# A change to a kernel

A Trainium2 kernel in Tile. Each change is traced through the code before it is run; then its result is given, and at the end why.

## The inputs

From the reference program:

~~~python
D_MODEL = 1024
BATCH = 1
SEQ = 1024
DEPTH = 1
GRID_W = 64
CTX_LEN = 256
EPS = 1e-6
GLA_HEADS = 4
GLA_DK = 64
GLA_DV = 128
GLA_QK = GLA_HEADS * GLA_DK
GLA_V = GLA_HEADS * GLA_DV
GLA_RANK = 16
GLA_TAU = 16.0
GLA_CHUNK = 64
FNET_GROUPS = 4
FNET_GD = 64
FNET_W = FNET_GROUPS * FNET_GD
RG_HEADS = 4
RG_HD = 64
RG_W = RG_HEADS * RG_HD
RG_C = 8.0
CONV_W = 4
CONV_LEFT = 1
MIX_W = GLA_V + FNET_W + RG_W
D_FF = -(-8 * D_MODEL // (3 * 256)) * 256
OFF_K = GLA_QK
OFF_V = OFF_K + GLA_QK
OFF_DEC = OFF_V + GLA_V
OFF_OG = OFF_DEC + 2 * GLA_RANK
OFF_F = OFF_OG + GLA_V
OFF_RX = OFF_F + FNET_W
OFF_RG = OFF_RX + RG_W
N_IN = OFF_RG + RG_W
IN_SPLITS = (OFF_K, OFF_V, OFF_DEC, OFF_OG, OFF_F, OFF_RX, OFF_RG)
kernel_name = 'hybrid_gla_fnet_rglru_prefix_dit'
_drawn_inputs = setup_inputs
def setup_inputs(seed: int = 0) -> dict:
    key = jax.random.key(seed)
    ks = jax.random.split(key, 26)
    D = D_MODEL
    def nrm(k, shape, s):
        return jax.random.normal(k, shape, jnp.float32) * s
    u = jax.random.uniform(ks[19], (DEPTH, 2, RG_W), jnp.float32, 0.9, 0.999)
    p = u ** (1.0 / RG_C)
    rg_lam = jnp.log(p) - jnp.log1p(-p)
    return {
        'x': nrm(ks[0], (BATCH, SEQ, D), 1.0),
        'c': nrm(ks[1], (BATCH, D), 1.0),
        'ctx': nrm(ks[2], (BATCH, CTX_LEN, D), 1.0),
        'c_ctx': nrm(ks[3], (D,), 1.0),
        'w_ada': nrm(ks[4], (DEPTH, D, 6 * D), D ** -0.5),
        'b_ada': nrm(ks[5], (DEPTH, 6 * D), 0.01),
        'g_pre_mix': 1.0 + nrm(ks[6], (DEPTH, D), 0.05),
        'g_post_mix': 1.0 + nrm(ks[7], (DEPTH, D), 0.05),
        'g_pre_ffn': 1.0 + nrm(ks[8], (DEPTH, D), 0.05),
        'g_post_ffn': 1.0 + nrm(ks[9], (DEPTH, D), 0.05),
        'w_in': nrm(ks[10], (DEPTH, D, N_IN), D ** -0.5),
        'w_dec': nrm(ks[11], (DEPTH, 2, GLA_RANK, GLA_QK), GLA_RANK ** -0.5),
        'b_dec': nrm(ks[12], (DEPTH, 2, GLA_QK), 0.1),
        'g_gla': 1.0 + nrm(ks[13], (DEPTH, GLA_DV), 0.05),
        'w_conv': nrm(ks[14], (DEPTH, CONV_W, RG_W), CONV_W ** -0.5),
        'b_conv': nrm(ks[15], (DEPTH, RG_W), 0.01),
        'w_rg_a': nrm(ks[16], (DEPTH, 2, RG_HEADS, RG_HD, RG_HD), RG_HD ** -0.5),
        'b_rg_a': nrm(ks[17], (DEPTH, 2, RG_W), 0.01),
        'w_rg_x': nrm(ks[18], (DEPTH, 2, RG_HEADS, RG_HD, RG_HD), RG_HD ** -0.5),
        'b_rg_x': nrm(ks[20], (DEPTH, 2, RG_W), 0.01),
        'rg_lam': rg_lam,
        'w_out': nrm(ks[21], (DEPTH, MIX_W, D), MIX_W ** -0.5),
        'w_ffn_gate': nrm(ks[22], (DEPTH, D, D_FF), D ** -0.5),
        'w_ffn_up': nrm(ks[23], (DEPTH, D, D_FF), D ** -0.5),
        'w_ffn_down': nrm(ks[24], (DEPTH, D_FF, D), D_FF ** -0.5),
    }
def setup_inputs(seed=0):
    import zlib
    import numpy as np
    out = dict(_drawn_inputs(seed))
    spreads = {}
    factors = {'ctx': 2.971,
     'b_ada': 2.997,
     'b_dec': 6.745,
     'g_gla': 8.0,
     'b_conv': 5.612,
     'b_rg_a': 64.0,
     'b_rg_x': 64.0}
    for name, (base, spread) in spreads.items():
        noise = np.random.default_rng([zlib.crc32(name.encode()), seed]).standard_normal(out[name].shape)
        drawn = base * np.exp(spread * noise) if base else spread * noise
        out[name] = jnp.asarray(drawn.astype(out[name].dtype))
    for name, factor in factors.items():
        out[name] = (out[name] * factor).astype(out[name].dtype)
    return out
~~~

## The kernel

This version passes the check below. Parts that the changes do not touch are left out, as marked.

~~~python
import math
from contextlib import ExitStack
import numpy as np
import concourse.bass as bass
import concourse.tile as tile
from concourse import mybir
from concourse._compat import with_exitstack
F32 = mybir.dt.float32
F32R = mybir.dt.float32r
I32 = mybir.dt.int32
AF = mybir.ActivationFunctionType
ALU = mybir.AluOpType
P = 128
D = 1024
T = 1024
TC = 256
KB = D // P
EPS = 1e-6
DFF = 2816
NFF = DFF // P
TB = T // P
C_Q, C_K, C_V, C_DEC, C_OG, C_F, C_RX, C_RG = 0, 256, 512, 1024, 1056, 1568, 1824, 2080
S_C, S_CC, S_GPM, S_BSH, S_BSC, S_BDEC, S_WCONV, S_BCONV = 0, 8, 16, 24, 32, 40, 44, 52
S_BRA, S_BRX, S_LAM, S_GGLA, S_N = 54, 58, 62, 66, 67
NPG = 43
NHP = 12
@with_exitstack
def tile_trunk(ctx: ExitStack, tc: tile.TileContext, A: dict):
    nc = tc.nc
    V, S, G, PE = nc.vector, nc.scalar, nc.gpsimd, nc.tensor
    pool = ctx.enter_context(tc.tile_pool(name="sb", bufs=1))
    psum = ctx.enter_context(tc.tile_pool(name="ps", bufs=1, space=bass.MemoryType.PSUM))
    dram = ctx.enter_context(tc.tile_pool(name="dr", bufs=1, space=bass.MemoryType.DRAM))
    names = {"pg": set(), "hp": set()}
    def pg(shape=(P, 1024), dt=F32, name="pg"):
        t = pool.tile(list(shape), dt, tag="pg", bufs=NPG, name=name)
        names["pg"].add(t.name)
        return t
    def hp(shape=(P, 512), dt=F32, name="hp"):
        t = pool.tile(list(shape), dt, tag="hp", bufs=NHP, name=name)
        names["hp"].add(t.name)
        return t
    def sm(name, n=1, bufs=24):
        return pool.tile([P, n], F32, tag=f"sm{n}", bufs=bufs, name=name)
    def mm(name="mm"):
        return psum.tile([P, 512], F32, tag="mm", bufs=4, name=name)
    def aux(name="aux"):
        return psum.tile([P, 512], F32, tag="aux", bufs=4, name=name)
    def load(dst, src):
        return nc.sync.dma_start(dst, src)
    DATA = mybir.DependencyInfo(mybir.DependencyClass.NoSync, mybir.DependencyReason.DATA)
    tabled = []
    def act(*a, **k):
        i = S.activation(*a, **k)
        if tabled:
            tc.add_manual_dep(i.ins, tabled[-1].ins.name, DATA, reason="table order")
        tabled.append(i)
        return i
    def mm3(out, lh, ll, rh, rl, start, stop):
        i = PE.matmul(out, lh, rh, start=start, stop=False)
        PE.matmul(out, lh, rl, start=False, stop=False)
        PE.matmul(out, ll, rh, start=False, stop=stop)
        return i
    def split(raw, shape, name="w", eng=None):
        hi = pg(shape, F32R, name + "_hi")
        lo = pg(shape, F32R, name + "_lo")
        S.copy(hi, raw)
        (eng or V).tensor_sub(lo, raw, hi.bitcast(F32))
        return hi, lo
    def fl(ap, d):
        return ap[:, ::-1] if d else ap
    sml = pool.tile([P, S_N], F32, name="sml")
    load(sml, A["smalls"])
    cm = pool.tile([P, 6, P], F32, name="cm")
    ident, wmask, Cd, Sd, ones = (cm[:, i, :] for i in range(5))
    sel = cm[:, 5, 0:8]
# ... lines 77 to 83 left out
    def rstd(ss, n, name="rs", cols=1):
        t = sm(name + "t", cols)
        V.tensor_scalar(t, ss, 1.0 / n, EPS, op0=ALU.mult, op1=ALU.add)
        r = sm(name, cols)
        G.tensor_tensor(out=r, in0=t, in1=mhalf.to_broadcast([P, cols]), op=ALU.pow)
        return r
    s32 = pool.tile([P, KB, 32], F32, name="s32")
# ... lines 91 to 100 left out
    NS = 9
# ... lines 102 to 105 left out
    V.tensor_mul(sp, sp, w_)
    V.tensor_scalar(y_, lam, -1.0, 0.0, op0=ALU.mult, op1=ALU.max)
    V.tensor_add(sp, sp, y_)
    sp2, sm4 = sm("sp2", 4), sm("sm4", 4)
    V.tensor_scalar_mul(sp2, sp, 2.0)
    V.tensor_scalar_mul(sm4, sp, -4.0)
    ada_ps = mm("ada_ps")
    def ada_k(k):
        for i in range(2):
            raw = pg(name="ada_raw")
            load(raw, A["w_ada"][k * P:(k + 1) * P, i * D:(i + 1) * D])
            for j in range(2):
                q = 32 * (2 * i + j)
                PE.matmul(ada_ps[q:q + 32, :], s32[:, k, :], raw[:, j * 512:(j + 1) * 512], start=k == 0, stop=k == KB - 1)
    Acol = pool.tile([P, KB, 2], F32, name="Acol")
    Bcol = pool.tile([P, KB, 2], F32, name="Bcol")
    def row_block(src, r0):
        xb = pg(name="xb")
        load(xb, src[r0:r0 + P, :])
        return xb
    def norm(xb):
        junk = pool.tile([P, 1024], mybir.dt.bfloat16, tag="junk", bufs=1, name="junk")
        ss = sm("ss")
        S.activation(junk, xb, AF.Square, accum_out=ss)
        r = rstd(ss, D)
        V.tensor_scalar_mul(xb, xb, r)
    def transposed(blocks):
        n = len(blocks) * P
        per = 512 // n
        for k0 in range(0, KB, per):
            ps = aux("xT_ps")
            for i in range(per):
                for j, xb in enumerate(blocks):
                    PE.transpose(ps[:, i * n + j * P:i * n + (j + 1) * P], xb[:, (k0 + i) * P:(k0 + i + 1) * P], ident)
            for i in range(per):
                yield k0 + i, ps[:, i * n:(i + 1) * n]
    def modulate(kps, which, hi_of, lo_of):
        for kk, ps in kps:
            f = hp((P, ps.shape[1]), name="xT")
            S.activation(f, ps, AF.Identity, bias=Bcol[:, kk, which:which + 1], scale=Acol[:, kk, which:which + 1])
            V.tensor_copy(hi_of(kk), f)
            V.tensor_sub(lo_of(kk), f, hi_of(kk).bitcast(F32))
    ada_k(0)
    ada_k(1)
    load(cm, A["cmat"])
    cb = [row_block(A["ctx"], i * P) for i in range(2)]
    for k in range(2, KB):
        ada_k(k)
    for xb in cb:
        norm(xb)
    cT = list(transposed(cb))
    ada_sb = hp(name="ada_sb")
    S.copy(ada_sb, ada_ps)
    pc = mm("ada_pc")[:, 0:32].rearrange("p (m j i) -> p m j i", j=4, i=2)
    for m in range(4):
        PE.matmul(pc[:, m], ada_sb[:, m * P:(m + 1) * P], sel, start=True, stop=True)
    pcv = pc.rearrange("p m j i -> p j m i")
    def col8(c0):
        return sml[:, c0:c0 + 8].rearrange("p (j m) -> p j m", j=2).unsqueeze(3).to_broadcast([P, 2, 4, 2])
    Av, Bv = (t.rearrange("p (j m) i -> p j m i", j=2) for t in (Acol, Bcol))
    V.tensor_add(Av, pcv[:, 2:4], col8(S_BSC))
    V.scalar_tensor_tensor(Av, Av, 1.0, col8(S_GPM), op0=ALU.add, op1=ALU.mult)
    V.tensor_add(Bv, pcv[:, 0:2], col8(S_BSH))
    def w_T(c0, n=P):
        raw = pg((P, KB, n), name="wraw")
        load(raw, A["w_in"][:, c0:c0 + n].rearrange("(k p) n -> p k n", p=P))
        return split(raw, (P, KB, n))
    def z_c(w, ev):
        hi, lo = w
        ps = mm("zc")[:, 0:TC]
        for k in range(KB):
            mm3(ps, hi[:, k, :], lo[:, k, :], hc[0][k // 4][:, k % 4, :], hc[1][k // 4][:, k % 4, :], k == 0, k == KB - 1)
        ev(ps)
    def z_T(w, ev, halves=(0, 1)):
        hi, lo = w
        for h in halves:
            ps = mm("z")
            for k in range(KB):
                mm3(ps, hi[:, k, :], lo[:, k, :], hl[0][h][k // 2][:, k % 2, :], hl[1][h][k // 2][:, k % 2, :], k == 0, k == KB - 1)
            ev(ps, h)
    def w_N_load(cols):
        n = sum(w for _, w in cols)
        per = 1024 // n
        raws = []
        for k0 in range(0, KB, per):
            kn = min(per, KB - k0)
            raw = pg((P, kn, n), name="wraw")
            o = 0
            for c0, w in cols:
                load(raw[:, :, o:o + w], A["w_in"][k0 * P:(k0 + kn) * P, c0:c0 + w].rearrange("(k p) n -> p k n", p=P))
                o += w
            raws.append(raw)
        return raws
    def w_N_split(raws, eng=None):
        out = []
        for raw in raws:
            hi, lo = split(raw, raw.shape, eng=eng)
            out += [(hi[:, k, :], lo[:, k, :]) for k in range(raw.shape[1])]
        return out
    def w_N(cols):
        return w_N_split(w_N_load(cols))
    def z_N(w, n, ev, blocks, c=False):
        ps, i = None, 0
        for m in blocks:
            if i == 0:
                ps = mm("zn")
            o = ps[:, i * n:(i + 1) * n]
            for k in range(KB):
                if c:
                    lh, ll = (hc[s][k // 4][:, k % 4, m * P:(m + 1) * P] for s in range(2))
                else:
                    lh, ll = (hl[s][m // 4][k // 2][:, k % 2, (m % 4) * P:(m % 4 + 1) * P] for s in range(2))
                mm3(o, lh, ll, w[k][0], w[k][1], k == 0, k == KB - 1)
            i += 1
            if n > 256 or i == 2:
                ev(ps[:, 0:i * n].rearrange("p (i n) -> p i n", i=i), m - i + 1)
                i = 0
    w_v = [w_N_split(w_N_load([(C_V, 256), (C_DEC, 32)]), G)]
    xb0 = [row_block(A["x"], i * P) for i in range(2)]
    hc = [[pg((P, 4, TC), F32R, f"hc{s}{i}") for i in range(2)] for s in range(2)]
    for t in hc[0] + hc[1]:
        names["pg"].discard(t.name)
    modulate(cT, 1, lambda kk: hc[0][kk // 4][:, kk % 4, :], lambda kk: hc[1][kk // 4][:, kk % 4, :])
    w_k = [w_T(C_K)]
    xb0 += [row_block(A["x"], i * P) for i in range(2, 4)]
    wdec = hp(name="wdec")
    load(wdec, A["wdec"])
    w_k.append(w_T(C_K + P))
    w_rx = [w_T(C_RX)]
    for xb in xb0:
        norm(xb)
    hl = [[[pg((P, 2, 512), F32R, name=f"hl{s}{h}") for _ in range(4)] for h in range(2)] for s in range(2)]
    zdec = pg(name="zdec")
    G.memset(zdec, 0.0)
    zdec_c = hp((P, TC), name="zdec_c")
    G.memset(zdec_c, 0.0)
    vN = [[None] * 2 for _ in range(2)]
    vNc = [hp((P, 2, 256), name="vNc") for _ in range(2)]
    zdt = hp((P, TB, 32), name="zdt")
    def z_v0(blocks, c=False):
        def ev(ps, m):
            S.copy(vNc[0][:, m, :] if c else vN[0][m // 4][:, m % 4, :], ps[:, 0, 0:256])
            V.tensor_copy(zdt[:, m, :], ps[:, 0, 256:288])
        z_N(w_v[0], 288, ev, blocks, c)
        tp = aux("dec_tr")
        for i, m in enumerate(blocks):
            PE.transpose(tp[0:32, i * P:(i + 1) * P], zdt[:, m, :], ident)
        n = len(blocks) * P
        V.tensor_copy(zdec_c[0:32, :] if c else zdec[0:32, blocks[0] * P:blocks[0] * P + n], tp[0:32, 0:n])
    def z_v1(blocks, c=False):
        z_N(w_v[1], 256, lambda ps, m: S.copy(vNc[1] if c else vN[1][m // 4][:, m % 4:m % 4 + 2, :], ps), blocks, c)
    z_v0([0, 1], True)
    cx = pg((P, 4, TC), name="cx")
    kTc, uTc = cx[:, 0:2, :], cx[:, 2:4, :]
    z_c(w_k[0], lambda ps: S.copy(kTc[:, 0, :], ps))
    z_c(w_k[1], lambda ps: S.copy(kTc[:, 1, :], ps))
    w_rx.append(w_T(C_RX + P))
    def conv(ps, o, blk, n, L):
        zx = hp(name="zx")
        S.copy(zx[:, 0:n], ps)
        z = zx[:, 0:n].rearrange("p (r l) -> p r l", l=L)
        o = o.rearrange("p (r l) -> p r l", l=L)
        w = [sml[:, S_WCONV + 2 * j + blk:][:, 0:1] for j in range(4)]
        S.activation(o, ps.rearrange("p (r l) -> p r l", l=L), AF.Identity, scale=w[1], bias=sml[:, S_BCONV + blk:][:, 0:1])
        V.scalar_tensor_tensor(o[:, :, 1:], z[:, :, :L - 1], w[0], o[:, :, 1:], op0=ALU.mult, op1=ALU.add)
        V.scalar_tensor_tensor(o[:, :, :L - 1], z[:, :, 1:], w[2], o[:, :, :L - 1], op0=ALU.mult, op1=ALU.add)
        V.scalar_tensor_tensor(o[:, :, :L - 2], z[:, :, 2:], w[3], o[:, :, :L - 2], op0=ALU.mult, op1=ALU.add)
    def mod_half(h, xb):
        modulate(transposed(xb), 0, lambda kk: hl[0][h][kk // 2][:, kk % 2, :], lambda kk: hl[1][h][kk // 2][:, kk % 2, :])
    mod_half(0, xb0)
    xb1 = [row_block(A["x"], i * P) for i in range(4, 8)]
    for xb in xb1:
        norm(xb)
    for blk in range(2):
        z_c(w_rx[blk], lambda ps: conv(ps, uTc[:, blk, :], blk, TC, TC))
    kT = [pg(name="kT") for _ in range(2)]
    uT = [pg(name="uT") for _ in range(2)]
    def z_k(p, h):
        z_T(w_k[p], lambda ps, h: S.copy(kT[p][:, h * 512:(h + 1) * 512], ps), (h,))
    def z_rx(blk, h):
        z_T(w_rx[blk], lambda ps, h: conv(ps, uT[blk][:, h * 512:(h + 1) * 512], blk, 512, 64), (h,))
    la_c = pg((P, 2, 2, TC), name="la_c")
    la = [[pg(name="la") for d in range(2)] for p in range(2)]
    def decays(items):
        todo = []
        for dst, zd, p, d, w in items:
            ps = aux("dec_ps")
            PE.matmul(ps[:, 0:w], wdec[:, d * 256 + p * P:d * 256 + (p + 1) * P], zd[:, 0:w], start=True, stop=True)
            bias = sml[:, S_BDEC + 2 * d + p:][:, 0:1]
            e = hp(name="la_e")[:, 0:w]
            S.activation(e, ps[:, 0:w], AF.Abs, bias=bias)
            V.tensor_scalar(dst, ps[:, 0:w], bias, 0.0, op0=ALU.add, op1=ALU.min)
            act(e, e, AF.Exp, scale=-1.0)
            todo.append((e, dst))
        for e, dst in todo:
            act(e, e, AF.Ln, bias=1.0)
            V.tensor_sub(dst, dst, e)
    def decays_l(h):
        decays([(la[p][d][:, h * 512:(h + 1) * 512], zdec[:, h * 512:(h + 1) * 512], p, d, 512) for p in range(2) for d in range(2)])
    s_ctx = [[None] * 2 for _ in range(2)]
    sc = hp((P, 4, P), name="s_ctx")
    PD = [(p, d) for p in range(2) for d in range(2)]
    def ctx_exp(p, d):
        b = hp(name="b_c")[:, 0:TC]
        fb, fa = fl(b, d), fl(la_c[:, p, d, :], d)
        for i in range(2):
            V.tensor_tensor_scan(fb[:, i * P:(i + 1) * P], ones, fa[:, i * P:(i + 1) * P], 0.0 if i == 0 else fb[:, P - 1:P],
                                 op0=ALU.mult, op1=ALU.add)
        bl = sm("bl_c")
        V.tensor_scalar_mul(bl, b[:, (0 if d else TC - 1):][:, 0:1], 1.0 / 16)
        act(b, b, AF.Exp, bias=bl, scale=-1.0 / 16)
        V.tensor_mul(b, b, kTc[:, p, :])
        return b
    def ctx_tr(b):
        ps = aux("ctx_tr")
        for i in range(2):
            PE.transpose(ps[:, i * P:(i + 1) * P], b[:, i * P:(i + 1) * P], ident)
        kw = hp((P, 2, P), name="kw_c")
        V.tensor_copy(kw, ps[:, 0:TC].rearrange("p (i n) -> p i n", i=2))
        return kw
    def ctx_state(p, d, kw):
        st = aux("ctx_st")
        for h in range(2):
            for i in range(2):
                PE.matmul(st[h * 64:(h + 1) * 64, 0:P], kw[:, i, h * 64:(h + 1) * 64], vNc[p][:, i, h * P:(h + 1) * P],
                          start=i == 0, stop=i == 1)
        s_ctx[p][d] = sc[:, 2 * p + d, :]
        V.tensor_copy(s_ctx[p][d], st[:, 0:P])
    Ex, Kt, St = [[None] * 2 for _ in range(2)], [[None] * 2 for _ in range(2)], [[None] * 2 for _ in range(2)]
    def gla_exp(p, d):
# ... lines 336 to 346 left out
        act(gs, gs, AF.Exp, scale=1.0 / 16)
        ca = bv[:, :, 64:128] if d else bv[:, :, 0:64]
        V.tensor_sub(ca, ca, fl(bA, d).unsqueeze(2).to_broadcast([P, 8, 64]))
        K = pg(name="Kt")
        act(K, b, AF.Exp, scale=-1.0 / 16)
        act(b, b, AF.Exp, scale=1.0 / 16)
# ... lines 353 to 356 left out
    def order(q):
        return range(4 * q, min(4 * q + 4, 7))
    def gla_kT(p, d, q):
        tr = aux("k_tr")
        w = len(order(q)) * P
        for i, m in enumerate(order(q)):
            n = (7 - m) if d else m
            last = PE.transpose(tr[:, i * P:(i + 1) * P], Kt[p][d][:, n * P:(n + 1) * P], ident)
        kn = hp(name="kn")
        S.copy(kn[:, 0:w], tr[:, 0:w])
        return kn, last
# ... lines 368 to 387 left out
    def gla_states(p):
        gs = [gla_exp(p, d) for d in range(2)]
        kn = {}
        for q in range(2):
            for d in range(2):
                kn[q, d], mid = gla_kT(p, d, q)
        tp = [None] * 2
        for q in range(2):
            for d in range(2):
                tp[d] = gla_kv(p, d, q, kn[q, d], gs[d], tp[d])
        return mid
    qT = []
    def z_q(p, h):
        if h == 0:
            qT.append(pg(name="qT"))
        z_T(w_q[p], lambda ps, h: S.mul(qT[p][:, h * 512:(h + 1) * 512], ps, 0.125), (h,))
    imask = pool.tile([P, P], I32, name="imask")
    load(imask, A["imask"])
    on = [[None] * 2 for _ in range(2)]
    def gla_block(p, n):
        cs = slice(n * P, (n + 1) * P)
        qq = [qp[:, 2 * (n % 2) + d, :] for d in range(2)]
        for d in range(2):
            for h in range(2):
                r = slice(h * 64, (h + 1) * 64)
                (G if d else V).tensor_mul(qq[d][r, h * P:(h + 1) * P], qT[p][r, cs], Ex[p][d][r, cs])
        at = aux("attn")
        for d in range(2):
            mark = PE.matmul(at[:, d * 256:(d + 1) * 256], Kt[p][d][:, cs], qq[d], start=True, stop=True)
        am = hp((P, 2, P), name="am")
        atv = at.rearrange("p (d h i) -> p d h i", d=2, h=2)
        V.tensor_mul(am, atv[:, 0], wmask.unsqueeze(1).to_broadcast([P, 2, P]))
        V.copy_predicated(am, imask.unsqueeze(1).to_broadcast([P, 2, P]), atv[:, 1])
        o = aux("o")
        for h in range(2):
            oc = o[:, h * P:(h + 1) * P]
            for d in range(2):
                PE.matmul(oc, qq[d][:, h * P:(h + 1) * P], St[p][d][:, (7 - n) if d else n, :], start=d == 0, stop=False)
            PE.matmul(oc, am[:, h, :], vN[p][n // 4][:, n % 4, h * P:(h + 1) * P], start=False, stop=True)
        ss = sm("oss", 2)
        jk = pool.tile([P, P], mybir.dt.bfloat16, tag="jk", bufs=1, name="jk")
        for h in range(2):
            S.activation(jk, o[:, h * P:(h + 1) * P], AF.Square, accum_out=ss[:, h:h + 1])
        r = rstd(ss, P, "ors", 2)
        if n % 4 == 0:
            on[p][n // 4] = pg((P, 4, 256), name="on")
        for h in range(2):
            V.tensor_scalar_mul(on[p][n // 4][:, n % 4, h * P:(h + 1) * P], o[:, h * P:(h + 1) * P], r[:, h:h + 1])
        return mark
    def rg_gate(dst, u, blk, d, g, n):
        i4 = 2 * d + blk
        for h in range(0, n, 512):
            w = min(512, n - h)
            ps = aux("gate_ps")
            PE.matmul(ps[:, 0:w], gates[:, d * 4 + g * 2 + blk, :], u[:, h:h + w], start=True, stop=True)
            act(dst[:, h:h + w], ps[:, 0:w], AF.Tanh, bias=hb[:, g * 4 + i4:][:, 0:1], scale=0.5)
    def rg_decay(a, tr, blk, d):
        i4 = 2 * d + blk
        act(a, tr, AF.Exp, bias=sm4[:, i4:i4 + 1], scale=sm4[:, i4:i4 + 1])
        act(tr, tr, AF.Tanh, bias=sp2[:, i4:i4 + 1], scale=sp2[:, i4:i4 + 1])
    def rg_input(a, tr, ti):
        act(tr, tr, AF.Sqrt)
        V.scalar_tensor_tensor(tr, a, 1.0, tr, op0=ALU.add, op1=ALU.mult)
        V.scalar_tensor_tensor(ti, ti, 0.5, tr, op0=ALU.mult, op1=ALU.mult)
# ... lines 452 to 468 left out
    def rg_gates(blk, d):
        tr, ti, a = pg(name="tr"), pg(name="ti"), pg(name="a")
        rg_gate(tr, uT[blk], blk, d, 0, T)
        rg_gate(ti, uT[blk], blk, d, 1, T)
        rg_decay(a, tr, blk, d)
        V.scalar_tensor_tensor(ti, ti, 1.0, uT[blk], op0=ALU.add, op1=ALU.mult)
        return a, tr, ti
    def rg_scan(blk, d, part):
        a, tr, ti = part
        rg_input(a, tr, ti)
        V.tensor_tensor_scan(fl(a, d), fl(a, d), fl(ti, d), h0[:, 2 * d + blk:][:, 0:1], op0=ALU.mult, op1=ALU.add)
        if d == 0:
            hR.append(a)
        else:
            G.tensor_add(hR[blk], hR[blk], a)
    def ada_row(c0, fn):
        acc = pg(name="ada_acc")
        G.memset(acc, 0.0)
# ... lines 487 to 503 left out
        rows.append(row)
    def times_row(src, plus):
        def fn(dst, ps, h):
            g = hp(name="g_row")
            load(g, A[src][h * 512:(h + 1) * 512].partition_broadcast(P))
            V.scalar_tensor_tensor(dst, ps, plus, g, op0=ALU.add, op1=ALU.mult)
        return fn
    rows = []
    sh2 = sm("sh2", KB)
    def all_rows():
        yield from ada_row(2 * D, times_row("g_post_mix", 0.0))
        yield from ada_row(4 * D, times_row("g_pre_ffn", 1.0))
        yield from ada_row(3 * D, None)
    row_steps = all_rows()
    def ada_step(n=1):
        for _ in range(n):
            next(row_steps, None)
    vN[0][0] = pg((P, 4, 256), name="vN")
# ... lines 522 to 525 left out
    for blk in range(2):
        z_rx(blk, 0)
    vN[0][1] = pg((P, 4, 256), name="vN")
# ... lines 529 to 537 left out
    for blk in range(2):
# ... lines 539 to 541 left out
        vN[1][i] = pg((P, 4, 256), name="vN")
# ... lines 543 to 570 left out
    def z_f(blk, h):
        z_T(w_f[blk], lambda ps, h: S.copy(zf[blk][:, h * 512:(h + 1) * 512], ps), (h,))
# ... lines 573 to 585 left out
    rg_scan(0, 0, part)
    with tc.issue_after(mark[0].ins):
        z_f(1, 1)
    mark += [gla_block(1, n) for n in range(2, 4)]
    part = rg_gates(0, 1)
    mark += [gla_block(1, n) for n in range(4, 6)]
    rg_scan(0, 1, part)
    mark += [gla_block(1, n) for n in range(6, 8)]
    ada_step(4)
    w_rg = [w_T(C_RG)]
    w_rg.append(w_T(C_RG + P))
    yfr = [pg((P, 4, 256), name="yfr") for _ in range(4)]
    def z_rg(blk):
        def ev(ps, h):
            for j in range(2):
                act(yfr[2 * h + j][:, 2 + blk, :], ps[:, j * 256:(j + 1) * 256], AF.Gelu_apprx_tanh)
        z_T(w_rg[blk], ev)
    def y_rg(blk):
        for j in range(4):
            V.tensor_mul(yfr[j][:, 2 + blk, :], yfr[j][:, 2 + blk, :], hR[blk][:, j * 256:(j + 1) * 256])
    def fourier(zf, blk):
# ... lines 607 to 618 left out
        Z = pg((P, 2, 4, P), name="Zcs")
# ... lines 620 to 624 left out
        pc = aux("fc_ps")
# ... lines 626 to 641 left out
        V.tensor_add(yfr[3][:, blk, 0:1], yc[:, 256:257], ys[:, 256:257])
        V.tensor_copy(yfr[2][:, blk, 0:1], cc[:, 0:1])
    z_rg(0)
    w_og = [w_N([(C_OG, 256)])]
    for d in range(2):
        rg_scan(1, d, rg_gates(1, d))
    z_rg(1)
    alt = hp(name="alt")
    load(alt, A["alt"])
    dft = [[pg((P, 2, 512), name="dft") for _ in range(2)] for _ in range(2)]
    for s in range(2):
# ... lines 653 to 657 left out
    for blk in range(2):
        y_rg(blk)
    def z_og(p, blocks):
        def ev(ps, m):
            ge = hp((P, 2, 256), name="sog")
            act(ge, ps, AF.Silu)
            o = on[p][m // 4][:, m % 4:m % 4 + 2, :]
            V.tensor_mul(o, o, ge)
        z_N(w_og[p], 256, ev, blocks)
# ... lines 667 to 669 left out
    def w_o(k):
        raw = pg(name="wo_raw")
        load(raw, A["w_out"][k * P:(k + 1) * P, :])
        wo.append(split(raw, (P, 1024), name="wo"))
# ... lines 674 to 677 left out
    x1d = dram.tile([T, D], F32, name="x1d")
    ggla = sml[:, S_GGLA:S_GGLA + 1]
    hx = []
    seven = {}
    def operand(name):
        seven[name] = [[pg((P, 2, 512), F32R, f"{name}_{s}") for _ in range(2)] for s in range(2)]
    def put(name, n, src):
        cs = slice(n * P, (n + 1) * P)
        for i in range(2):
            hi = seven[name][0][i][:, :, cs]
            S.copy(hi, src[:, 2 * i:2 * i + 2, :])
            V.tensor_sub(seven[name][1][i][:, :, cs], src[:, 2 * i:2 * i + 2, :], hi.bitcast(F32))
    def y_block(n):
        yh, yl = pg((P, KB, P), F32R, "yh"), pg((P, KB, P), F32R, "yl")
        ps = aux("y_tr")
        for k in range(4):
            PE.transpose(ps[:, k * P:(k + 1) * P], on[k // 2][n // 4][:, n % 4, (k % 2) * P:(k % 2 + 1) * P], ident)
        psv = ps.rearrange("p (k n) -> p k n", k=4)
        S.activation(yh[:, 0:4, :], psv, AF.Copy, scale=ggla)
        V.scalar_tensor_tensor(yl[:, 0:4, :], psv, ggla, yh[:, 0:4, :].bitcast(F32), op0=ALU.mult, op1=ALU.subtract)
        fr = yfr[n // 2][:, :, (n % 2) * P:(n % 2 + 1) * P]
        S.copy(yh[:, 4:8, :], fr)
        V.tensor_sub(yl[:, 4:8, :], fr, yh[:, 4:8, :].bitcast(F32))
        return yh, yl
    def ff_load(f, name):
        raw = pg((P, KB, P), name="wf_raw")
        load(raw, A[name][:, f * P:(f + 1) * P].rearrange("(k p) n -> p k n", p=P))
        return raw
# ... lines 706 to 710 left out
    def ff_b1(f):
        b1s[f] = split(g_raw[f], (P, KB, P), name="b1")
    def ff_gate(f):
        g_raw[f] = ff_load(f, "w_gate")
    def ff_up(f):
        u_raw[f] = ff_load(f, "w_up")
    def x_rows(n):
        xr = pg(name="xr")
        load(xr, A["x"][n * P:(n + 1) * P, :])
        return xr
    def x_product(n, between):
        yh, yl = yb[n]
        xr = x_rows(n) if n < TB - 1 else xr7
        tt = []
        ss = sm("oss", 2)
        last = n == TB - 1
        pss = [mm("o_ps") for _ in range(2)]
        def terms(k, h):
            mm3(pss[h], yh[:, k, :], yl[:, k, :], wo[k][0][:, h * 512:(h + 1) * 512], wo[k][1][:, h * 512:(h + 1) * 512],
                k == 0, k == KB - 1)
        if last:
            for k in range(KB):
                for h in range(2):
                    terms(k, h)
        for h in range(2):
            ps = pss[h]
            if not last:
                for k in range(KB):
                    terms(k, h)
            junk = pool.tile([P, 1024], mybir.dt.bfloat16, tag="junk", bufs=1, name="junk")
            S.activation(junk[:, 0:512], ps, AF.Square, accum_out=ss[:, h:h + 1])
            t1 = hp(name="t1")
            V.tensor_mul(t1, ps, gt1[:, h * 512:(h + 1) * 512])
            tt.append(t1)
            if h == 0:
                between()
        if n + 2 < TB:
            yb.append(y_block(n + 2))
        s1 = sm("s1")
        V.tensor_add(s1, ss[:, 0:1], ss[:, 1:2])
        r = rstd(s1, D)
        ss2 = sm("oss", 2)
        junk = pool.tile([P, 1024], mybir.dt.bfloat16, tag="junk", bufs=1, name="junk")
        for h in range(2):
            hs = slice(h * 512, (h + 1) * 512)
            V.scalar_tensor_tensor(xr[:, hs], tt[h], r, xr[:, hs], op0=ALU.mult, op1=ALU.add)
            S.activation(junk[:, hs], xr[:, hs], AF.Square, accum_out=ss2[:, h:h + 1])
        nc.scalar.dma_start(x1d[n * P:(n + 1) * P, :], xr)
        s2 = sm("s2")
        V.tensor_add(s2, ss2[:, 0:1], ss2[:, 1:2])
        r2 = rstd(s2, D)
        xn = pg(name="xn")
        for h in range(2):
            hs = slice(h * 512, (h + 1) * 512)
            V.scalar_tensor_tensor(xn[:, hs], xr[:, hs], r2, sc2[:, hs], op0=ALU.mult, op1=ALU.mult)
        return xn
    def x_transposed(n, xn):
        x = pg((P, KB, P), name="hx")
        for g in range(2):
            ps = aux("x_tr")
            for k in range(4):
                PE.transpose(ps[:, k * P:(k + 1) * P], xn[:, (4 * g + k) * P:(4 * g + k + 1) * P], ident)
            for k in range(4):
                kk = 4 * g + k
                S.activation(x[:, kk, :], ps[:, k * P:(k + 1) * P], AF.Identity, bias=sh2[:, kk:kk + 1])
        hx.append(x)
        if n == 0:
            operand("a11")
            operand("a12")
        if n < 4:
            put("a11", n, x[:, 0:4, :])
            put("a12", n, x[:, 4:8, :])
    def sums(n):
        a11, a12, a21, a22 = hx[n][:, 0:4], hx[n][:, 4:8], hx[n + 4][:, 0:4], hx[n + 4][:, 4:8]
        s1, s2, s3, s4 = (hp((P, 4, P), name=f"s{i}") for i in range(1, 5))
        V.tensor_add(s1, a21, a22)
        V.tensor_sub(s2, s1, a11)
        G.tensor_sub(s3, a11, a21)
        G.tensor_sub(s4, a12, s2)
        if n == 0:
            for name in ("s1", "s2", "s3", "s4", "a22"):
                operand(name)
        put("s1", n, s1)
        put("s2", n, s2)
        put("s3", n, s3)
        put("s4", n, s4)
        put("a22", n, a22)
    xn = None
    for n in range(TB):
        xn = x_product(n, lambda: x_transposed(n - 1, xn) if n else None)
        if n == TB - 3:
            ff_gate(0)
            ff_b1(0)
        if n == TB - 2:
            ff_gate(1)
            ff_b1(1)
            xr7 = x_rows(n + 1)
            sums(0)
            sums(1)
    hd = dram.tile([P, NFF, 2, 512], F32, name="hd")
    fx = {}
    def prod(w, c, name, bank):
        o = seven[name]
        ps = bank("prod")
        for k in range(4):
            mm3(ps, w[0][:, c + k, :], w[1][:, c + k, :], o[0][k // 2][:, k % 2, :], o[1][k // 2][:, k % 2, :], k == 0, k == 3)
        return ps
    def first(f):
        p1, c11 = hp(name="p1"), hp(name="c11")
        S.copy(p1, prod(b1s[f], 0, "a11", mm))
        V.tensor_add(c11, p1, prod(b1s[f], 4, "a12", aux))
        S.activation(c11, c11, AF.Silu)
        fx[f] = p1, c11
    def t_split(f):
        g, u = g_raw.pop(f), u_raw.pop(f)
        ta, tb = pg((P, KB, P), name="ta"), pg((P, KB, P), name="tb")
        V.tensor_sub(ta[:, 0:4], u[:, 0:4], g[:, 0:4])
        V.tensor_sub(ta[:, 4:8], u[:, 4:8], ta[:, 0:4])
        G.tensor_sub(tb[:, 0:4], u[:, 4:8], u[:, 0:4])
        G.tensor_sub(tb[:, 4:8], g[:, 4:8], ta[:, 4:8])
        wa = split(ta, (P, KB, P), name="wa")
        hi, lo = hp((P, 4, P), F32R, "b22h"), hp((P, 4, P), F32R, "b22l")
        S.copy(hi, u[:, 4:8])
        V.tensor_sub(lo, u[:, 4:8], hi.bitcast(F32))
        wb = split(tb, (P, KB, P), name="wb")
        return wa, wb, (hi, lo)
# ... lines 837 to 841 left out
        V.tensor_add(u, u, prod(wa, 4, "s2", aux))
        V.tensor_add(c12, p5, prod(b22, 0, "s4", mm))
# ... lines 844 to 846 left out
        V.tensor_add(u, u, prod(wb, 0, "s3", aux))
        G.tensor_add(p5, p5, u)
        V.tensor_add(c21, u, prod(wb, 4, "a22", mm))
# ... lines 850 to 852 left out
    def keep(f, h, t):
        nc.scalar.dma_start(hd[:, f, h, :], t)
    EARLY = 3
    first(0)
    ff_gate(2)
    ff_b1(2)
    first(1)
    sums(2)
    x_transposed(TB - 1, xn)
    first(2)
    ff_gate(0)
    ff_up(0)
    w = t_split(0)
    sums(3)
    for f in range(1, EARLY):
        ff_gate(f)
        ff_up(f)
# ... lines 870 to 884 left out
    NK = NFF // 2
    LOOK = 4
    H, w1 = {}, {}
    dn_ops = {}
    def h_load(f, j):
        if f not in H:
            H[f] = pg((P, 2, 512), name="h")
        load(H[f][:, j, :], hd[:, f, j, :])
    def w_load(i, j, k, dst=None):
        t = hp(name="wd_raw") if dst is None else dst
        r = (i * NK + k) * P
        load(t, A["w_down"][r:r + P, j * 512:(j + 1) * 512])
        return t
    def halves(raw, name):
        t = pg((P, 2, 512), F32R, name)
        S.copy(t[:, 0, :], raw)
        V.tensor_sub(t[:, 1, :], raw, t[:, 0, :].bitcast(F32))
        return t
# ... lines 903 to 947 left out
    def tok(d, n, name):
        if n % 2 == 0:
            d[n // 2] = pg((P, 2, 512), name=name)
        return d[n // 2][:, n % 2, :]
    def square(t, n):
        junk = pool.tile([P, 1024], mybir.dt.bfloat16, tag="junk", bufs=1, name="junk")
        S.activation(junk[:, 0:512], t, AF.Square, accum_out=ssd[:, n:n + 1])
    def out_rows(n, other, j, t):
# ... lines 956 to 958 left out
        s2 = sm("s2")
        junk = pool.tile([P, 1024], mybir.dt.bfloat16, tag="junk", bufs=1, name="junk")
        S.activation(junk[:, 0:512], t, AF.Square, accum_out=s2)
        (V if n >= 4 else G).tensor_mul(t, t, gt2[:, j * 512:(j + 1) * 512])
        s1 = sm("s1")
# ... lines 964 to 1005 left out
    def prepare():
        s = next(ahead, None)
        if s:
            prep(*s)
    def down():
        banks = None
        LAST = 9
# ... lines 1013 to 1031 left out
    for _ in range(LOOK):
        prepare()
    down()
    def in_order(prefix):
        first, seen = [], set()
        for ins in nc.cur_bb.bb.instructions:
            for o in getattr(ins, "outs", []):
                t = getattr(o, "bass_ap", None)
                nm = t.tensor.name if t is not None else None
                if nm in prefix and nm not in seen:
                    seen.add(nm)
                    first.append(ins)
        for x, y in zip(first, first[1:]):
            if x is not y:
                tc.add_manual_dep(y, x.name, DATA, reason="memory in program order")
# ... lines 1047 to 1049 left out
def _layout(inp):
    f32 = np.float32
    a = {k: np.asarray(v) for k, v in inp.items()}
    def cols(v):
        return np.ascontiguousarray(v.reshape(-1, P).T)
    b_ada = a["b_ada"].reshape(6, D)
    sm = [cols(a["c"]), cols(a["c_ctx"]), cols(a["g_pre_mix"]), cols(b_ada[0]), cols(b_ada[1]), cols(a["b_dec"]),
          cols(a["w_conv"]), cols(a["b_conv"]), cols(a["b_rg_a"]), cols(a["b_rg_x"]), cols(a["rg_lam"]), cols(a["g_gla"])]
    wdec = np.zeros((P, 512), f32)
    for d in range(2):
        wdec[16 * d:16 * d + 16, 256 * d:256 * d + 256] = a["w_dec"][0, d]
    gates = np.zeros((P, 8, P), f32)
    for d in range(2):
        for g, nm in enumerate(("w_rg_a", "w_rg_x")):
            for blk in range(2):
                for h in range(2):
# ... lines 1066 to 1082 left out
    alt = np.tile((1.0 - 2.0 * (t % 2)).astype(f32), (P, 1))
# ... lines 1084 to 1090 left out
def kernel(**inputs):
# ... lines 1092 to 1095 left out
    for name, arr in _layout(inputs).items():
        arr = np.ascontiguousarray(arr)
        arrays["in_" + name] = arr
        aps[name] = nc.dram_tensor("in_" + name, arr.shape, mybir.dt.from_np(arr.dtype), kind="ExternalInput").ap()
    aps["out"] = nc.dram_tensor("out", (T, D), F32, kind="ExternalOutput").ap()
# ... lines 1101 to 1105 left out
~~~

## The check

Each version is built for the chip and then run in the instruction-level simulator with its race detector on. The run must end, and the outputs must be finite and agree with the reference within bounds. A version can fail by a data race, a semaphore race, a deadlock, NaN or inf, wrong values, a read of memory that it has not written, or a refusal by the build. The simulator fills memory that was never written with NaN and refuses most reads of bytes that still belong to an earlier tile. Tile gives a tile its slot at its first write; tiles of one tag take their slots in the order in which the code first writes them, while other ready work may be reordered; a deadlock over slots is found when the kernel is built.

## Change 1, to the kernel above

~~~diff
--- before.py
+++ after.py
@@ -109,14 +109,16 @@
     sp2, sm4 = sm("sp2", 4), sm("sm4", 4)
     V.tensor_scalar_mul(sp2, sp, 2.0)
     V.tensor_scalar_mul(sm4, sp, -4.0)
-    ada_ps = mm("ada_ps")
-    def ada_k(k):
-        for i in range(2):
-            raw = pg(name="ada_raw")
-            load(raw, A["w_ada"][k * P:(k + 1) * P, i * D:(i + 1) * D])
-            for j in range(2):
-                q = 32 * (2 * i + j)
-                PE.matmul(ada_ps[q:q + 32, :], s32[:, k, :], raw[:, j * 512:(j + 1) * 512], start=k == 0, stop=k == KB - 1)
+    def ada_half(h):
+        ps = aux("ada_ps")
+        for k in range(KB):
+            raw = pg((P, 2, 512), name="ada_raw")
+            load(raw, A["w_ada"][k * P:(k + 1) * P, 0:2 * D].rearrange("p (i n) -> p i n", i=2)[:, :, h * 512:(h + 1) * 512])
+            for i in range(2):
+                for j in range(2):
+                    q = 32 * (2 * i + j)
+                    PE.matmul(ps[q:q + 32, 0:256], s32[:, k, :], raw[:, i, j * 256:(j + 1) * 256], start=k == 0, stop=k == KB - 1)
+        return ps
     Acol = pool.tile([P, KB, 2], F32, name="Acol")
     Bcol = pool.tile([P, KB, 2], F32, name="Bcol")
     def row_block(src, r0):
@@ -145,37 +147,33 @@
             S.activation(f, ps, AF.Identity, bias=Bcol[:, kk, which:which + 1], scale=Acol[:, kk, which:which + 1])
             V.tensor_copy(hi_of(kk), f)
             V.tensor_sub(lo_of(kk), f, hi_of(kk).bitcast(F32))
-    ada_k(0)
-    ada_k(1)
+    def columns(h, ps):
+        sb = hp((P, 256), name="ada_sb")
+        S.copy(sb, ps[:, 0:256])
+        pc = aux("ada_pc")[:, 0:16].rearrange("p (m q) -> p m q", q=8)
+        for m in range(2):
+            PE.matmul(pc[:, m], sb[:, m * P:(m + 1) * P], sel, start=True, stop=True)
+        pcv = pc.rearrange("p m (i j w) -> p i j m w", i=2, j=2)
+        def col4(c0):
+            return sml[:, c0 + 4 * h:c0 + 4 * h + 4].rearrange("p (j m) -> p j m", j=2).unsqueeze(3).to_broadcast([P, 2, 2, 2])
+        Av, Bv = (t[:, 4 * h:4 * h + 4, :].rearrange("p (j m) w -> p j m w", j=2) for t in (Acol, Bcol))
+        V.tensor_add(Av, pcv[:, 1], col4(S_BSC))
+        V.scalar_tensor_tensor(Av, Av, 1.0, col4(S_GPM), op0=ALU.add, op1=ALU.mult)
+        V.tensor_add(Bv, pcv[:, 0], col4(S_BSH))
     load(cm, A["cmat"])
     cb = [row_block(A["ctx"], i * P) for i in range(2)]
-    for k in range(2, KB):
-        ada_k(k)
+    ada_ps = ada_half(0)
     for xb in cb:
         norm(xb)
     cT = list(transposed(cb))
-    ada_sb = hp(name="ada_sb")
-    S.copy(ada_sb, ada_ps)
-    pc = mm("ada_pc")[:, 0:32].rearrange("p (m j i) -> p m j i", j=4, i=2)
-    for m in range(4):
-        PE.matmul(pc[:, m], ada_sb[:, m * P:(m + 1) * P], sel, start=True, stop=True)
-    pcv = pc.rearrange("p m j i -> p j m i")
-    def col8(c0):
-        return sml[:, c0:c0 + 8].rearrange("p (j m) -> p j m", j=2).unsqueeze(3).to_broadcast([P, 2, 4, 2])
-    Av, Bv = (t.rearrange("p (j m) i -> p j m i", j=2) for t in (Acol, Bcol))
-    V.tensor_add(Av, pcv[:, 2:4], col8(S_BSC))
-    V.scalar_tensor_tensor(Av, Av, 1.0, col8(S_GPM), op0=ALU.add, op1=ALU.mult)
-    V.tensor_add(Bv, pcv[:, 0:2], col8(S_BSH))
     def w_T(c0, n=P):
         raw = pg((P, KB, n), name="wraw")
         load(raw, A["w_in"][:, c0:c0 + n].rearrange("(k p) n -> p k n", p=P))
         return split(raw, (P, KB, n))
-    def z_c(w, ev):
+    def z_c(w, ks, ps):
         hi, lo = w
-        ps = mm("zc")[:, 0:TC]
-        for k in range(KB):
-            mm3(ps, hi[:, k, :], lo[:, k, :], hc[0][k // 4][:, k % 4, :], hc[1][k // 4][:, k % 4, :], k == 0, k == KB - 1)
-        ev(ps)
+        for k in ks:
+            mm3(ps[:, 0:TC], hi[:, k, :], lo[:, k, :], hc[0][k // 4][:, k % 4, :], hc[1][k // 4][:, k % 4, :], k == 0, k == KB - 1)
     def z_T(w, ev, halves=(0, 1)):
         hi, lo = w
         for h in halves:
@@ -220,45 +218,66 @@
             if n > 256 or i == 2:
                 ev(ps[:, 0:i * n].rearrange("p (i n) -> p i n", i=i), m - i + 1)
                 i = 0
-    w_v = [w_N_split(w_N_load([(C_V, 256), (C_DEC, 32)]), G)]
+    raws = w_N_load([(C_V, 256), (C_DEC, 32)])
+    columns(0, ada_ps)
+    hc = [[pg((P, 4, TC), F32R, f"hc{s}{i}") for i in range(2)] for s in range(2)]
+    def mod_c(h):
+        modulate(cT[4 * h:4 * h + 4], 1, lambda kk: hc[0][kk // 4][:, kk % 4, :], lambda kk: hc[1][kk // 4][:, kk % 4, :])
+    mod_c(0)
+    w_v = [w_N_split(raws, G)]
+    w_k = [w_T(C_K + p * P) for p in range(2)]
+    zvc = [mm("zvc") for _ in range(2)]
+    zkc = [mm("zkc") for _ in range(2)]
+    def ctx_products(ks):
+        for m in range(2):
+            for k in ks:
+                mm3(zvc[m][:, 0:288], *(hc[s][k // 4][:, k % 4, m * P:(m + 1) * P] for s in range(2)), *w_v[0][k], k == 0, k == KB - 1)
+        for p in range(2):
+            z_c(w_k[p], ks, zkc[p])
+    ctx_products(range(4))
+    ada_ps = ada_half(1)
     xb0 = [row_block(A["x"], i * P) for i in range(2)]
-    hc = [[pg((P, 4, TC), F32R, f"hc{s}{i}") for i in range(2)] for s in range(2)]
-    for t in hc[0] + hc[1]:
-        names["pg"].discard(t.name)
-    modulate(cT, 1, lambda kk: hc[0][kk // 4][:, kk % 4, :], lambda kk: hc[1][kk // 4][:, kk % 4, :])
-    w_k = [w_T(C_K)]
+    columns(1, ada_ps)
+    mod_c(1)
+    w_rx = [w_T(C_RX)]
     xb0 += [row_block(A["x"], i * P) for i in range(2, 4)]
-    wdec = hp(name="wdec")
-    load(wdec, A["wdec"])
-    w_k.append(w_T(C_K + P))
-    w_rx = [w_T(C_RX)]
+    wdec_raw, wdec = hp(name="wdec_raw"), hp((P, 512), F32R, "wdec")
+    load(wdec_raw, A["wdec"])
+    S.copy(wdec, wdec_raw)
+    V.tensor_sub(wdec[32:64, :], wdec_raw[32:64, :], wdec[32:64, :].bitcast(F32))
     for xb in xb0:
         norm(xb)
     hl = [[[pg((P, 2, 512), F32R, name=f"hl{s}{h}") for _ in range(4)] for h in range(2)] for s in range(2)]
-    zdec = pg(name="zdec")
-    G.memset(zdec, 0.0)
-    zdec_c = hp((P, TC), name="zdec_c")
-    G.memset(zdec_c, 0.0)
+    zdec = pg((P, 1024), F32R, name="zdec")
+    zdec_c = hp((P, TC), F32R, name="zdec_c")
     vN = [[None] * 2 for _ in range(2)]
     vNc = [hp((P, 2, 256), name="vNc") for _ in range(2)]
-    zdt = hp((P, TB, 32), name="zdt")
-    def z_v0(blocks, c=False):
-        def ev(ps, m):
-            S.copy(vNc[0][:, m, :] if c else vN[0][m // 4][:, m % 4, :], ps[:, 0, 0:256])
-            V.tensor_copy(zdt[:, m, :], ps[:, 0, 256:288])
-        z_N(w_v[0], 288, ev, blocks, c)
+    def v0_parts(zdt, j, v, ps):
+        S.copy(v, ps[:, 0:256])
+        z, zh = ps[:, 256:288], zdt[:, j, :]
+        V.tensor_copy(zh[:, 0:64].bitcast(F32R).rearrange("p (i n) -> p i n", i=2), z.unsqueeze(1).to_broadcast([P, 2, 32]))
+        V.tensor_sub(zh[:, 64:96], z, zh[:, 0:32])
+    def dec_T(zdt, n, dst):
         tp = aux("dec_tr")
-        for i, m in enumerate(blocks):
-            PE.transpose(tp[0:32, i * P:(i + 1) * P], zdt[:, m, :], ident)
-        n = len(blocks) * P
-        V.tensor_copy(zdec_c[0:32, :] if c else zdec[0:32, blocks[0] * P:blocks[0] * P + n], tp[0:32, 0:n])
+        for i in range(n):
+            PE.transpose(tp[0:96, i * P:(i + 1) * P], zdt[:, i, :], ident)
+        V.tensor_copy(dst, tp[0:96, 0:n * P])
+    def z_v0(blocks):
+        zdt = hp((P, 4, 96), name="zdt")
+        z_N(w_v[0], 288, lambda ps, m: v0_parts(zdt, m - blocks[0], vN[0][m // 4][:, m % 4, :], ps[:, 0, :]), blocks)
+        n = len(blocks)
+        dec_T(zdt, n, zdec[0:96, blocks[0] * P:(blocks[0] + n) * P])
     def z_v1(blocks, c=False):
         z_N(w_v[1], 256, lambda ps, m: S.copy(vNc[1] if c else vN[1][m // 4][:, m % 4:m % 4 + 2, :], ps), blocks, c)
-    z_v0([0, 1], True)
+    ctx_products(range(4, KB))
     cx = pg((P, 4, TC), name="cx")
     kTc, uTc = cx[:, 0:2, :], cx[:, 2:4, :]
-    z_c(w_k[0], lambda ps: S.copy(kTc[:, 0, :], ps))
-    z_c(w_k[1], lambda ps: S.copy(kTc[:, 1, :], ps))
+    zdt_c = hp((P, 4, 96), name="zdt")
+    for m in range(2):
+        v0_parts(zdt_c, m, vNc[0][:, m, :], zvc[m])
+    dec_T(zdt_c, 2, zdec_c[0:96, :])
+    for p in range(2):
+        S.copy(kTc[:, p, :], zkc[p][:, 0:TC])
     w_rx.append(w_T(C_RX + P))
     def conv(ps, o, blk, n, L):
         zx = hp(name="zx")
@@ -277,7 +296,9 @@
     for xb in xb1:
         norm(xb)
     for blk in range(2):
-        z_c(w_rx[blk], lambda ps: conv(ps, uTc[:, blk, :], blk, TC, TC))
+        ps = mm("zc")
+        z_c(w_rx[blk], range(KB), ps)
+        conv(ps[:, 0:TC], uTc[:, blk, :], blk, TC, TC)
     kT = [pg(name="kT") for _ in range(2)]
     uT = [pg(name="uT") for _ in range(2)]
     def z_k(p, h):
@@ -290,7 +311,7 @@
         todo = []
         for dst, zd, p, d, w in items:
             ps = aux("dec_ps")
-            PE.matmul(ps[:, 0:w], wdec[:, d * 256 + p * P:d * 256 + (p + 1) * P], zd[:, 0:w], start=True, stop=True)
+            PE.matmul(ps[:, 0:w], wdec[0:96, d * 256 + p * P:d * 256 + (p + 1) * P], zd[0:96, 0:w], start=True, stop=True)
             bias = sml[:, S_BDEC + 2 * d + p:][:, 0:1]
             e = hp(name="la_e")[:, 0:w]
             S.activation(e, ps[:, 0:w], AF.Abs, bias=bias)
@@ -438,7 +459,7 @@
         i4 = 2 * d + blk
         for h in range(0, n, 512):
             w = min(512, n - h)
-            ps = aux("gate_ps")
+            ps = (mm if n == TC else aux)("gate_ps")
             PE.matmul(ps[:, 0:w], gates[:, d * 4 + g * 2 + blk, :], u[:, h:h + w], start=True, stop=True)
             act(dst[:, h:h + w], ps[:, 0:w], AF.Tanh, bias=hb[:, g * 4 + i4:][:, 0:1], scale=0.5)
     def rg_decay(a, tr, blk, d):
@@ -587,12 +608,11 @@
     with tc.issue_after(mark[0].ins):
         z_f(1, 1)
     mark += [gla_block(1, n) for n in range(2, 4)]
+    w_rg = [w_T(C_RG)]
     part = rg_gates(0, 1)
     mark += [gla_block(1, n) for n in range(4, 6)]
     rg_scan(0, 1, part)
     mark += [gla_block(1, n) for n in range(6, 8)]
-    ada_step(4)
-    w_rg = [w_T(C_RG)]
     w_rg.append(w_T(C_RG + P))
     yfr = [pg((P, 4, 256), name="yfr") for _ in range(4)]
     def z_rg(blk):
@@ -642,6 +662,7 @@
         V.tensor_add(yfr[3][:, blk, 0:1], yc[:, 256:257], ys[:, 256:257])
         V.tensor_copy(yfr[2][:, blk, 0:1], cc[:, 0:1])
     z_rg(0)
+    ada_step(4)
     w_og = [w_N([(C_OG, 256)])]
     for d in range(2):
         rg_scan(1, d, rg_gates(1, d))
@@ -681,12 +702,12 @@
     seven = {}
     def operand(name):
         seven[name] = [[pg((P, 2, 512), F32R, f"{name}_{s}") for _ in range(2)] for s in range(2)]
-    def put(name, n, src):
+    def put(name, n, src, eng=V):
         cs = slice(n * P, (n + 1) * P)
         for i in range(2):
             hi = seven[name][0][i][:, :, cs]
             S.copy(hi, src[:, 2 * i:2 * i + 2, :])
-            V.tensor_sub(seven[name][1][i][:, :, cs], src[:, 2 * i:2 * i + 2, :], hi.bitcast(F32))
+            eng.tensor_sub(seven[name][1][i][:, :, cs], src[:, 2 * i:2 * i + 2, :], hi.bitcast(F32))
     def y_block(n):
         yh, yl = pg((P, KB, P), F32R, "yh"), pg((P, KB, P), F32R, "yl")
         ps = aux("y_tr")
@@ -732,6 +753,8 @@
             for k in range(KB):
                 for h in range(2):
                     terms(k, h)
+                if k == 4:
+                    between()
         for h in range(2):
             ps = pss[h]
             if not last:
@@ -742,7 +765,7 @@
             t1 = hp(name="t1")
             V.tensor_mul(t1, ps, gt1[:, h * 512:(h + 1) * 512])
             tt.append(t1)
-            if h == 0:
+            if h == 0 and not last:
                 between()
         if n + 2 < TB:
             yb.append(y_block(n + 2))
@@ -759,7 +782,7 @@
         s2 = sm("s2")
         V.tensor_add(s2, ss2[:, 0:1], ss2[:, 1:2])
         r2 = rstd(s2, D)
-        xn = pg(name="xn")
+        xn = xn7 if last else pg(name="xn")
         for h in range(2):
             hs = slice(h * 512, (h + 1) * 512)
             V.scalar_tensor_tensor(xn[:, hs], xr[:, hs], r2, sc2[:, hs], op0=ALU.mult, op1=ALU.mult)
@@ -770,6 +793,10 @@
             ps = aux("x_tr")
             for k in range(4):
                 PE.transpose(ps[:, k * P:(k + 1) * P], xn[:, (4 * g + k) * P:(4 * g + k + 1) * P], ident)
+            if n >= 8:
+                k4 = slice(4 * g, 4 * g + 4)
+                V.tensor_add(x[:, k4, :], ps.rearrange("p (k t) -> p k t", k=4), sh2[:, k4].unsqueeze(2).to_broadcast([P, 4, P]))
+                continue
             for k in range(4):
                 kk = 4 * g + k
                 S.activation(x[:, kk, :], ps[:, k * P:(k + 1) * P], AF.Identity, bias=sh2[:, kk:kk + 1])
@@ -783,18 +810,25 @@
     def sums(n):
         a11, a12, a21, a22 = hx[n][:, 0:4], hx[n][:, 4:8], hx[n + 4][:, 0:4], hx[n + 4][:, 4:8]
         s1, s2, s3, s4 = (hp((P, 4, P), name=f"s{i}") for i in range(1, 5))
-        V.tensor_add(s1, a21, a22)
-        V.tensor_sub(s2, s1, a11)
-        G.tensor_sub(s3, a11, a21)
-        G.tensor_sub(s4, a12, s2)
         if n == 0:
             for name in ("s1", "s2", "s3", "s4", "a22"):
                 operand(name)
+        V.tensor_add(s1, a21, a22)
         put("s1", n, s1)
+        yield
+        V.tensor_sub(s2, s1, a11)
         put("s2", n, s2)
-        put("s3", n, s3)
+        yield
+        G.tensor_sub(s4, a12, s2)
         put("s4", n, s4)
-        put("a22", n, a22)
+        yield
+        G.tensor_sub(s3, a11, a21)
+        put("s3", n, s3, G)
+        yield
+        put("a22", n, a22, G)
+    def all_of(g):
+        for _ in g:
+            pass
     xn = None
     for n in range(TB):
         xn = x_product(n, lambda: x_transposed(n - 1, xn) if n else None)
@@ -805,8 +839,8 @@
             ff_gate(1)
             ff_b1(1)
             xr7 = x_rows(n + 1)
-            sums(0)
-            sums(1)
+            xn7 = pg(name="xn")
+            all_of(sums(0))
     hd = dram.tile([P, NFF, 2, 512], F32, name="hd")
     fx = {}
     def prod(w, c, name, bank):
@@ -853,17 +887,20 @@
     def keep(f, h, t):
         nc.scalar.dma_start(hd[:, f, h, :], t)
     EARLY = 3
+    all_of(sums(1))
     first(0)
     ff_gate(2)
     ff_b1(2)
     first(1)
-    sums(2)
     x_transposed(TB - 1, xn)
+    all_of(sums(2))
+    s_last = sums(3)
+    next(s_last)
     first(2)
     ff_gate(0)
     ff_up(0)
     w = t_split(0)
-    sums(3)
+    all_of(s_last)
     for f in range(1, EARLY):
         ff_gate(f)
         ff_up(f)
@@ -1057,7 +1094,8 @@
           cols(a["w_conv"]), cols(a["b_conv"]), cols(a["b_rg_a"]), cols(a["b_rg_x"]), cols(a["rg_lam"]), cols(a["g_gla"])]
     wdec = np.zeros((P, 512), f32)
     for d in range(2):
-        wdec[16 * d:16 * d + 16, 256 * d:256 * d + 256] = a["w_dec"][0, d]
+        for i in range(3):
+            wdec[32 * i + 16 * d:32 * i + 16 * d + 16, 256 * d:256 * d + 256] = a["w_dec"][0, d]
     gates = np.zeros((P, 8, P), f32)
     for d in range(2):
         for g, nm in enumerate(("w_rg_a", "w_rg_x")):
~~~

### Trace

1. Hunks in diff order.
 - `ada_k` becomes `ada_half(h)`: the accumulator moves from tag mm to tag aux (`ps = aux("ada_ps")`); 8 pg tiles (P,2,512) per half, quadrants q = 0, 32, 64, 96, columns 0:256.
 - `columns(h, ps)`: hp tile `ada_sb`, `aux("ada_pc")`, writes `Acol`/`Bcol` rows 4h to 4h+3.
 - `z_c` takes `ks` and `ps`.
 - Context products: `zvc` ×2 and `zkc` ×2 in mm, each accumulated in two halves; `mod_c(h)`; the `discard` of the hc names is gone.
 - Decay path: `wdec`, `zdec`, `zdec_c` become F32R with 96 rows; `zdt` is (P,4,96); both memsets are gone.
 - Context gates use mm; `w_rg` and `ada_step(4)` move.
 - Tail: `put(eng)`, `between()` at k == 4 for the last block, `xn7`, an `n >= 8` branch, generator `sums`, reordered calls.
 - `_layout` repeats `w_dec` at row offsets 0, 32, 64.

2. `ada_half` indexing. The load view is [P, 2, 512], with i choosing shift or scale and h the 512-column half. Matmul (i,j) takes `raw[:, i, j * 256:(j + 1) * 256]` into quadrant 32(2i+j). Output column c of that quadrant is model column 512h+256j+c. In `columns`, `sb[:, m * P:(m + 1) * P]` with `sel` gives 8 values per m, read as `(i j w)`. The index into Acol is 4h + 2j + m, so column 128(4h+2j+m) = 512h+256j+128m. The two agree, and `col4` uses the same j, m split over `c0 + 4 * h`. Each quadrant's first matmul has start, and on a bank the cleared bits belong to the written quadrants only, as the Trainium skill's PSUM page states. The four interleaved groups therefore do not disturb one another.

3. Do the aux slots suffice at the start? `aux` has `bufs=4`. First writes in code order begin with `ada_ps = ada_half(0)`: one slot.
 Next comes `cT = list(transposed(cb))`. With two blocks, n = 256 and per = 512 // 256 = 2, so `for k0 in range(0, KB, per)` runs k0 = 0, 2, 4, 6. Each trip calls `aux("xT_ps")`, so `list` materialises four banks: X0 (kk 0,1), X1 (2,3), X2 (4,5), X3 (6,7).
 After ada_ps, X0, X1, X2 the four slots are full. X3 needs a release.

4. Can X3 get its slot? ada_ps's last reader is `S.copy(sb, ps[:, 0:256])` in `columns(0, ada_ps)`. That copy needs only the accumulator and an hp slot, so it can run while X3 waits. Its release gives X3 the fourth slot. No cycle arises here. State now: X0, X1, X2, X3 hold all four aux slots.

5. What is the next aux first write? Inside `columns(0, ...)`: `pc = aux("ada_pc")[:, 0:16]`, written by `PE.matmul(pc[:, m], ...)`. It needs one of X0 to X3 to be released.
 The only readers of X0 are in `modulate`, reached by `mod_c(0)`: `S.activation(f, ps, AF.Identity, bias=Bcol[:, kk, which:which + 1], scale=Acol[:, kk, which:which + 1])`. For kk = 0 to 3 these read Acol and Bcol rows 0 to 3, which are written by `V.tensor_add(Av, pcv[:, 1], ...)` and `V.tensor_add(Bv, pcv[:, 0], ...)`, readers of ada_pc.
 So ada_pc waits for X0 or X1, X0 and X1 wait for Acol/Bcol, and Acol/Bcol wait for ada_pc. X2 and X3 wait even longer: their readers are in `mod_c(1)`, which needs `columns(1)`.

6. Could ada_pc take the slot freed by ada_ps instead of X3? Tiles of one tag are first written in code order, and X3's transposes precede the ada_pc matmul in the code. X3 is also ready sooner: its transposes need only the normalised cb rows and a slot, while ada_pc needs the copied sb as well. The slot goes to X3.
 Could fewer X banks be live? `cT` slices only Python views; a tile is released after all its accessors, and no X bank has another early end. Before the change this closed because both the accumulator and its columns were mm tiles (`ada_ps = mm("ada_ps")`, `mm("ada_pc")`), leaving aux to the four X banks. Now five tiles must be live in four slots.

7. Remaining places: mm. `zvc` ×2 and `zkc` ×2 take all four slots between the two `ctx_products` calls. The work between them, `ada_half(1)`, `columns(1)` and the transposed views, uses aux only. Thus mm itself closes no cycle.

8. Decay operands. Columns 0:64 of `zh` receive two rounded copies of z and 64:96 receive `z - zh[:, 0:32]`. Each sub has one PSUM input. wdec rows 0:32 and 64:96 are the high part; rows 32:64 become the low part by `V.tensor_sub(wdec[32:64, :], ...)`, all operands starting at partition 32. The sum is hi·hi + lo·hi + hi·lo. Were the zdec memsets needed for rows 96:128? The printed reader is `zd[0:96, 0:w]`, all of which `dec_T` writes.

9. Tail. `sums(0)` at n = 6 uses hx[0] and hx[4], and hx already has 0 to 5. `sums(1)` uses hx[5]; `between()` at k = 4 of the last block appends hx[6]; hx[7] is appended before `sums(2)` and `sums(3)`. The operands exist from `sums(0)`. `xn7` is bound at n = 6 and first written in block 7. The `n >= 8` branch is never entered. The hp count at `next(s_last)` is s1, three pairs p1/c11 and two b22 parts, then s2, s4, s3: at most 12. The pg order through the omitted parts (ada_row, down) cannot be totalled.

10. Forecast: the aux cycle of step 5 comes first, near the start of the kernel, and follows from printed lines on every order that keeps a tag's first writes in code order. The build should find it as a slot deadlock before any value is computed. The indexing and the decay arithmetic examined show no fault of their own.

Verdict before the run: it deadlocks (chance of passing: 8 in 100).

### Result

The version deadlocked.

~~~text
DeadlockException: Deadlock detected!
Tile ada_pc_213 (needed by I-214, InstMatmult from kernel.py::155) is waiting for a slot of tag 'aux' of pool 'ps' (bufs=4); all of that tag's slots are held by xT_ps_182, xT_ps_187, xT_ps_192, xT_ps_197.
If the tiles on a line above must be live at the same time, raise bufs= for their tag or give some of them another tag.
  line 1139, in kernel: with tile.TileContext(nc, schedule_with_timeline_sim=True) as tc:
~~~

## Trying a fix

Step 5 found this: `ada_pc_213`, needed by the matmul I-214, finds the four `aux` slots held by `xT_ps_182`, `187`, `192` and `197`. The first half's columns need another tag; the second half must stay in `aux`, because `zvc` and `zkc` then fill `mm`.

~~~diff
--- before.py
+++ after.py
@@ -151,5 +151,5 @@
         sb = hp((P, 256), name="ada_sb")
         S.copy(sb, ps[:, 0:256])
-        pc = aux("ada_pc")[:, 0:16].rearrange("p (m q) -> p m q", q=8)
+        pc = (aux if h else mm)("ada_pc")[:, 0:16].rearrange("p (m q) -> p m q", q=8)
         for m in range(2):
             PE.matmul(pc[:, m], sb[:, m * P:(m + 1) * P], sel, start=True, stop=True)
~~~

For h = 0 `mm` is empty, and its `ada_pc` is released by the column adds, so the last `zkc` gets its slot. For h = 1 `mod_c(0)` has released two banks of `xT_ps`, which leaves room for `ada_ps` and `ada_pc` beside the other two. The risk lies elsewhere: the longer-lived pages around `w_rg`, `ada_step(4)` and the context gates pass through left-out lines, whose slot counts cannot be totalled. Chance of passing: 66 in 100.

The patched version passed the check.

The run confirms that the one-line patch cures the deadlock; it was not run on a chip. The change's split into halves stays. In the patched version the first `ada_pc` takes an `mm` bank, so the fourth bank of `zvc` and `zkc` waits until the column adds have read it; its first product needs `mod_c(0)`, and so those adds, in any case. Another place to mend is `cT = list(transposed(cb))`, whose last two banks could be transposed after the first half's columns. The pass shows that the left-out lines which the forecast held open fit too.

## Why change 1 failed

The rule, from the statement on slots under "The check", is that a tag's tiles take their slots at their first write, in code order. A tile must therefore not queue for a tag while all its slots are held by tiles whose readers need that tile's result, or need a tile of the tag that is first written later still. The readers of `xT_ps_182` and `187` need this `ada_pc`; those of `xT_ps_192` and `197` need the second half's `ada_ps` and `ada_pc`, which come behind it in `aux`. Before the change `ada_ps` and `ada_pc` were both `mm` tiles, so the four transposed banks could fill `aux` and still be read.

On a chip. The build stops while the instructions are being ordered, so no program exists and nothing reaches a chip.

The trace in hindsight. The forecast was right. Step 5 decided it, with the count of four banks in step 3 and the hand-over of the `ada_ps` slot in step 4. Two side remarks are loose: step 1's "with 96 rows" describes the rows in use, since `wdec`, `zdec` and `zdec_c` keep P rows, and step 9's count "at `next(s_last)`" is reached only later, since `first(2)` and `t_split(0)` follow that call.

The deadlock itself settled nothing about steps 2, 8 and 9. Step 2 leaned on `sel`, whose contents are left out, and step 9's count of "at most 12" hp tiles equals `NHP` and takes earlier tiles as released, partly through left-out lines. The patched version leaves the column mapping, the decay path and the tail as the change wrote them, and it passes. That bears out their outcome in the check, though not each count on the way. The trace named no second fault, and none showed.

To carry over. When an accumulator or its small follow-up tile moves to another tag, list that tag's tiles in order of first write and count the earlier ones whose readers depend on the new tile or on a later tile of the tag. If a generator is drained with `list` before its consumer, each of its banks whose readers wait for such a tile counts as live.
